# A change to a kernel

A Trainium2 kernel in raw Bass. Each change is traced through the code before it is run; then its result is given, and at the end why.

## The inputs

From the reference program:

~~~python
D_MODEL = 1024
BATCH = 1
SEQ = 1024
DEPTH = 2
GRID_W = 64
N_META = 16
EPS = 1e-6
ATTN_HEADS = 8
ATTN_KV_HEADS = 2
HEAD_DIM = 128
KV_REP = ATTN_HEADS // ATTN_KV_HEADS
ROPE_AXIS_DIM = HEAD_DIM // 2
ROPE_THETA = 10000.0
Q_BLOCK = 128
ATTN_WIDTH = ATTN_HEADS * HEAD_DIM
KV_WIDTH = ATTN_KV_HEADS * HEAD_DIM
S5_WIDTH = D_MODEL
S5_GROUP = 16
S5_GROUPS = S5_WIDTH // S5_GROUP
S5_STATE = 64
EVEN_IN_WIDTH = 2 * ATTN_WIDTH + 2 * KV_WIDTH + 2 * S5_WIDTH
EVEN_SPLITS = (ATTN_WIDTH, ATTN_WIDTH + KV_WIDTH, ATTN_WIDTH + 2 * KV_WIDTH,
               2 * ATTN_WIDTH + 2 * KV_WIDTH, 2 * ATTN_WIDTH + 2 * KV_WIDTH + S5_WIDTH)
MLSTM_WIDTH = 2 * D_MODEL
MLSTM_HEADS = 8
MLSTM_HEAD_V = MLSTM_WIDTH // MLSTM_HEADS
MLSTM_HEAD_QK = MLSTM_HEAD_V // 2
CONV_W = 5
CHUNK = 64
PAD_FRONT = CHUNK - N_META
NEG_BIG = -1e9
N_EVEN = (DEPTH + 1) // 2
N_ODD = DEPTH // 2
kernel_name = 'hybrid_attn_s5_mlstm_encoder'
~~~

The reference program's inputs, by name, type and shape:

~~~text
x: float32 [1, 1024, 1024]
meta_tokens: float32 [16, 1024]
norm_pre: float32 [2, 1024]
norm_post: float32 [2, 1024]
w_in_even: float32 [1, 1024, 4608]
q_norm: float32 [1, 128]
k_norm: float32 [1, 128]
ssm_a_re: float32 [1, 2, 64, 64]
ssm_a_im: float32 [1, 2, 64, 64]
ssm_log_dt: float32 [1, 2, 64]
ssm_b_re: float32 [1, 2, 64, 64, 16]
ssm_b_im: float32 [1, 2, 64, 64, 16]
ssm_c_re: float32 [1, 2, 64, 16, 64]
ssm_c_im: float32 [1, 2, 64, 16, 64]
ssm_d: float32 [1, 1024]
w_glu: float32 [1, 1024, 1024]
b_glu: float32 [1, 1024]
w_out_even: float32 [1, 2048, 1024]
w_in_odd: float32 [1, 1024, 4096]
conv_w: float32 [1, 5, 2048]
conv_b: float32 [1, 2048]
w_q: float32 [1, 8, 256, 128]
w_k: float32 [1, 8, 256, 128]
w_v: float32 [1, 8, 256, 256]
w_igate: float32 [1, 2, 2048, 8]
b_igate: float32 [1, 2, 8]
w_fgate: float32 [1, 2, 2048, 8]
b_fgate: float32 [1, 2, 8]
w_ogate: float32 [1, 2048, 2048]
b_ogate: float32 [1, 2048]
head_norm: float32 [1, 2048]
mlstm_skip: float32 [1, 2048]
w_out_odd: float32 [1, 2048, 1024]
~~~

## The kernel

This version passes the check below. Parts that the changes do not touch are left out, as marked.

~~~python
from contextlib import ExitStack, contextmanager
import math
import numpy as np
import concourse.bass as bass
from concourse import mybir
D = 1024
L = 1040
META = 16
P = 128
KC = D // P
HEADS, KV, HD = 8, 2, 128
G, GP, NS = 64, 16, 64
T = P // GP
CH = L // T
GB = 8
W2 = 2048
MH, MV, MK = 8, 256, 128
# ... lines 18 to 20 left out
Q0, K0 = 0, HEADS * HD
GA0 = K0 + 2 * KV * HD
U0 = GA0 + HEADS * HD
GB0 = U0 + D
TILES = [(i * P, min(P, L - i * P)) for i in range(-(-L // P))]
# ... lines 26 to 33 stand in the diff
ACT = mybir.ActivationFunctionType
ALU = mybir.AluOpType
AX = mybir.AxisListType.X
class Signal:
    def __init__(self, sem, per=1, credit=0):
        self.sem, self.per, self.credit = sem, per, credit
# ... lines 40 to 43 left out
class Steps:
    def __init__(self, eng, sem):
        self.eng, self.sem, self.n, self.base = eng, sem, 0, 0
    def __call__(self, instruction):
        instruction.then_inc(self.sem, 1)
        self.n += 1
        self.eng.wait_ge(self.sem, self.base + self.n)
        return instruction
    def free(self, instruction):
        instruction.then_inc(self.sem, 1)
        self.n += 1
        return instruction
    @contextmanager
    def loop(self, count, per):
        before = self.n
        with self.eng.Fori(0, count) as i:
            self.n, self.base = 0, i * per + before
            yield i
            assert self.n == per, (self.n, per)
        self.n, self.base = before + count * per, 0
def trunk(nc, a, out):
    outer = ExitStack()
    Stage.finished = []
    with outer:
        top = Stage(nc, outer)
# ... lines 69 to 71 left out
        d = dict(
            res=dram("res", L, D), part=dram("part", NT, P, D), u=dram("u", G, GP, T, CH), y=dram("y", G, GP, T, CH),
            q=dram("q", HEADS, P, L), ga=dram("ga", HEADS, P, L), gb=dram("gb", KC, P, L),
            cat=dram("cat", 2 * KC, P, L), v=dram("v", MH, P, NT, MV), xc=dram("xc", 2 * KC, P, L),
# ... lines 76 to 78 left out
        )
        constants(nc, top, a, c)
        with ExitStack() as even:
# ... lines 82 to 88 stand in the diff
                front(nc, a, c, d, h, t, kr, vt)
            t["Z"] = se.sb("Z", [P, CH + 1, 2, G])
            s5_states(nc, c, d, t)
            heads(nc, c, d, kr, vt, t)
            s5_outputs(nc, c, d, t, vt)
# ... lines 94 to 107 left out
class Stage:
# ... lines 109 to 112 left out
    def sb(self, name, shape, dtype=F32):
        Stage.count += 1
        return self.stack.enter_context(self.nc.sbuf_tensor(f"{name}_{Stage.count}", shape, dtype))
    def ps(self, name, columns):
        Stage.count += 1
        return self.stack.enter_context(self.nc.psum_tensor(f"{name}_{Stage.count}", [P, columns], F32))
    def sem(self, name):
        Stage.count += 1
        self.sems.append(self.nc.alloc_semaphore(f"{name}_{Stage.count}"))
        return self.sems[-1]
# ... lines 123 to 134 left out
def rows_of(region):
    return region[:, PO:PO + L]
# ... lines 137 to 140 left out
    c["ident"] = top.sb("ident", [P, P])
    c["ones"] = top.sb("ones", [P, P])
# ... lines 143 to 147 left out
        pt = s.ps("pt", 512)
        loaded, turned = s.sem("params_loaded"), s.sem("turned")
# ... lines 150 to 171 left out
                nc.tensor.transpose(pt[:, 0:NA], ra[0:NA, :], c["ident"][0:NA, 0:NA])
# ... lines 173 to 177 left out
    def __init__(self, nc, s, units, tiles=None):
        assert units % 2 == 0
        self.nc, self.units = nc, units
        self.tiles = tiles or (KC,) * units
# ... lines 182 to 186 left out
        self.steps = s.sem("split_steps")
# ... lines 188 to 195 left out
        do = Steps(gp, self.steps)
# ... lines 197 to 208 left out
    def product(self, pe, i, u, region, x, first=True, last=True, between=None):
# ... lines 210 to 225 left out
ROWS = []
for _m in (112, 112, 128, 112, 112, 128, 112, 112, 112):
    ROWS.append((sum(n for _, n in ROWS), _m))
# ... lines 229 to 236 left out
def project_rows(nc, a, d, c, w_out, cat, layer, tiles, out=None, h=None):
    HK, SL, HQ = KC, 3, KC // 2
    NTL = len(tiles)
# ... lines 240 to 244 left out
    with stage(nc) as s:
# ... lines 246 to 255 left out
        turn = s.ps("turn", 1024)
# ... lines 257 to 266 left out
        stored = [s.sem(f"stored{b}") for b in range(2)]
        scaled, turned = s.sem("rows_scaled"), s.sem("rows_turned")
        hi_done, lo_done = s.sem("h_hi_done"), s.sem("h_lo_done")
        steps = s.sem("dve_steps")
# ... lines 271 to 276 left out
        with nc.Block() as block:
# ... lines 278 to 362 left out
                def turn_rows(t):
                    m = tiles[t][1]
                    pe.wait_ge(scaled, t + 1)
                    if t:
                        pe.wait_ge(lo_done, 2 * t)
                    for k in range(KC):
                        at = (k // 4) * 512 + (k % 4) * m
                        ins = nc.tensor.transpose(turn[:, at:at + m], y[0:m, t % 2, k * P:(k + 1) * P],
                                                  c["ident"][0:m, 0:m])
                        if k % 4 == 3:
                            ins.then_inc(turned, 1)
# ... lines 374 to 467 left out
            def _(dve):
# ... lines 469 to 482 left out
                def make(t):
# ... lines 484 to 497 left out
                    if more:
                        root(t, 1)
                        v.scalar_tensor_tensor(y[0:m, b, :], resid[0:m, b, :], stat[0:m, t, 1, 2:3], gain[0:m, 1, :],
                                               ALU.mult, ALU.mult).then_inc(scaled, 1)
                def lower(t):
                    off, m = tiles[t]
                    for n in range(2):
                        dve.wait_ge(hi_done, 2 * t + n + 1)
                        v.tensor_tensor(h[1][:, 4 * n:4 * n + 4, off:off + m],
                                        turn[:, 512 * n:512 * n + 4 * m].rearrange("p (k t) -> p k t", k=4),
                                        h[0][:, 4 * n:4 * n + 4, off:off + m].bitcast(F32),
                                        ALU.subtract).then_inc(lo_done, 1)
                for t in range(NTL + 1):
                    if t < NTL:
                        make(t)
                    if more and t:
                        lower(t - 1)
def s5_tensors(s):
    t = {}
    t["B"] = s.sb("B", [P, 2, G, GP])
# ... lines 518 to 525 stand in the diff
LN2_HI, LN2_LO = 0.693359375, -2.12194440e-4
PI2_A, PI2_B = 6.28125, 0.0019350051879882812
PI2_C = 2 * math.pi - PI2_A - PI2_B
GIVEN_LOADS = 16 * (6 + T)
def load_given(eng, a, given):
    loaded = given["loaded"]
    for r in range(2):
# ... lines 533 to 535 left out
        eng.dma_start(given["log_dt"][rows, :],
                      a["ssm_log_dt"][r:r + 1, :].broadcast_to([NS, G])).then_inc(loaded, 16)
# ... lines 538 to 547 left out
def complex_table(nc, do, out, tmp, pw, x, sign, groups=GB):
    v, tt = nc.vector, nc.vector.tensor_tensor
# ... lines 550 to 562 left out
def s5_states(nc, c, d, t):
    with stage(nc) as s:
        us = s.sb("us", [P, G, CH])
        table = s.sb("tab", [P, 2, 2, GB, T, GP])
        tmp = s.sb("tmp", [P, 2, GB, T, GP])
# ... lines 568 to 572 left out
        turned = s.flag("turned", per=4, credit=8)
        copied = s.flag("weights_copied", per=4, credit=4)
        summed = s.flag("summed", per=GB, credit=GB)
        stored = s.flag("stored", per=GB, credit=GB)
        steps = s.sem("dve_steps")
        uv = d["u"].rearrange("g p s c -> s p g c")
        with nc.Block() as block:
# ... lines 580 to 627 left out
            def _(act):
                copied.start(act)
                stored.start(act)
                with act.Fori(0, G // GB // 2) as i:
                    for b in range(2):
                        nb = i * 2 + b
                        for m in range(4):
                            turned.wait(act, nb, m + 1)
                            summed.wait(act, nb, 2 * m + 2 - GB)
                            nc.scalar.activation(wl[:, 2 * m:2 * m + 2, :, :].rearrange("p g q m -> p (g q m)"),
                                                 tp[m % 2][:, :], ACT.Copy).then_inc(copied.sem, 1)
                        for g in range(GB):
                            summed.wait(act, nb, g + 1)
                            gg = bass.ds(nb * GB + g, 1)
                            nc.scalar.activation(
                                t["Z"][:, 1:CH + 1, :, gg].rearrange("p c q g -> p q (c g)"),
                                zp[g % 4][:, 0:2 * CH].rearrange("p (q c) -> p q c", q=2),
                                ACT.Copy).then_inc(stored.sem, 1)
# ... lines 646 to 661 stand in the diff
    K = 2 * BACK + GP
    HALF = GB // 2
    NB = G // GB
    with stage(nc) as s:
        us = s.sb("us", [P, 2, GB, CH])
# ... lines 667 to 669 left out
        diag = s.sb("diag", [GP, G, GP])
        table = s.sb("tab", [P, 3, 2, GB, T, GP])
        tmp = s.sb("tmp", [P, 2, GB // 2, T, GP])
# ... lines 673 to 679 stand in the diff
        u_loaded = [s.sem(f"u_loaded{b}") for b in range(2)]
        built, gathered = s.sem("table_built"), s.sem("states_gathered")
# ... lines 682 to 684 left out
        y_stored = [s.sem(f"outputs_stored{b}") for b in range(2)]
        steps = s.sem("dve_steps")
# ... lines 687 to 770 left out
                def mix(n):
                    b = n % 2
                    pe.wait_ge(u_loaded[b], 16 * T * (n // 2 + 1))
                    pe.wait_ge(gathered, 2 * n + 2)
                    pe.wait_ge(windowed[b], 16 * T * (n // 2 + 1))
                    for m in range(GB):
                        at = n * GB + m
                        if at >= 4:
                            pe.wait_ge(y_copied, at - 3)
                        o = yp[at % 4][:, 0:CH]
                        nc.tensor.matmul(o, toe[:, b, m, :], us[:, b, m, :], start=True, stop=False)
                        for q in range(2):
                            last = nc.tensor.matmul(o, table[:, n % 3, q, m].rearrange(flat), rhs[:, b, m, q, :],
                                                    start=False, stop=(q == 1))
                        last.then_inc(done, 1)
# ... lines 786 to 823 left out
SCALE = HD ** -0.5
class UnitWeights:
    def __init__(self, nc, s, tiles, buffers=2):
        self.nc, self.tiles, self.buffers = nc, tiles, buffers
# ... lines 828 to 844 left out
        tiles, b = slice(part * half, (part + 1) * half), u % self.buffers
# ... lines 846 to 850 left out
    def step(self, pe, u, j, k, bank, x, first=True, last=True):
        kc, (off, n) = self.tiles[u], PIECES[j]
# ... lines 853 to 861 left out
GATE_PARTS = [(0, 4, 0), (4, 8, 1), (8, 9, 0)]
# ... lines 863 to 870 left out
def front(nc, a, c, d, h, t, kr, vt):
    NB, NTL, NP = 3, len(ROWS), len(PIECES)
# ... lines 873 to 881 left out
    rest = together[19:]
    copies = [u for u, (kind, _) in enumerate(units) if kind not in "ab"]
    base = {"q": Q0, "k": K0, "v": K0 + KV * HD, "a": GA0, "u": U0, "b": GB0}
# ... lines 885 to 887 left out
    with stage(nc) as s:
# ... lines 889 to 905 left out
        pw = scratch[:, 24 * G:].rearrange("p (e q g) -> p e q g", q=2, g=G)
# ... lines 907 to 909 left out
        pt = s.sb("pt", [P, 2, 4, G])
        reg = [s.ps(f"r{b}", 1536) for b in range(2)]
        bank = s.ps("bank0", 512), s.ps("bank1", 512)
# ... lines 913 to 915 left out
        scaled, turned = s.sem("rows_scaled"), s.sem("rows_turned")
# ... lines 917 to 928 left out
        steps = s.sem("dve_steps")
# ... lines 930 to 937 left out
        with nc.Block() as block:
# ... lines 939 to 983 left out
            def _(pe):
                def turn(n):
                    m = ROWS[n][1]
                    pe.wait_ge(scaled, n + 1)
                    for k in range(KC):
                        if n and k % 4 == 0:
                            pe.wait_ge(hi_done, 2 * n - 1 + k // 4)
                            pe.wait_ge(lo_done, 2 * n - 1 + k // 4)
                        ins = nc.tensor.transpose(bank[k // 4][:, (k % 4) * m:(k % 4 + 1) * m],
                                                  y[0:m, n % 2, k * P:(k + 1) * P], c["ident"][0:m, 0:m])
                        if k % 4 == 3:
                            ins.then_inc(turned, 1)
# ... lines 996 to 1016 left out
                    nc.tensor.matmul(bank[p % 2][:, 0:m], c["ones"][:, :], sq[:, off:off + m],
                                     start=True, stop=True).then_inc(ss, 1)
                def turn_values(n, part):
                    t0, t1, b = GATE_PARTS[part]
                    if part == 0:
                        pe.wait_ge(v_copied, NP * (n + 1))
                        pe.wait_ge(root, NP * (n + 1))
# ... lines 1024 to 1030 stand in the diff
                def turn_c(n):
                    q, k = divmod(n, 2)
                    if n == 0:
# ... lines 1034 to 1049 left out
                            nc.tensor.transpose(bank[0][:, q * G:(q + 1) * G], a_in[:, q, :], c["ident"][0:G, 0:G])
# ... lines 1051 to 1064 left out
            def _(act):
# ... lines 1066 to 1072 left out
                def piece(u, p):
# ... lines 1074 to 1086 left out
                    elif kind in "kq":
# ... lines 1088 to 1093 left out
                        nc.scalar.activation(qg[:, off:off + m], src, ACT.Copy,
                                             scale=c["col"](kind + "_norm", 0)).then_inc(gained, 1)
# ... lines 1096 to 1099 left out
                    elif kind == "v":
# ... lines 1101 to 1104 left out
                        nc.scalar.activation(vf[:, off:off + m], src, ACT.Copy).then_inc(v_copied, 1)
# ... lines 1106 to 1112 left out
                def roots(r, p):
                    off, m = PIECES[p]
                    act.wait_ge(ss, NP * r + p + 1)
                    if p == 0 and r:
                        act.wait_ge(normed, r)
                    nc.scalar.activation(rs[:, off:off + m], bank[p % 2][:, 0:m], ACT.Sqrt, bias=c["eps"][:, :],
# ... lines 1119 to 1127 stand in the diff
                    if u in norm_at:
                        r = norm_at[u]
                        kind, n = units[u]
                        act.wait_ge(normed, r + 1)
                        if kind == "k":
                            nc.scalar.activation(kr[0][:, n, :], resn, ACT.Copy).then_inc(k_hi, 1)
# ... lines 1134 to 1140 left out
                for n in range(NTL + 1):
                    if n < NTL:
                        m = ROWS[n][1]
                        act.wait_ge(loaded[n % NB], sum(16 * (2 if ROWS[i][0] < META else 1)
                                                        for i in range(n % NB, n + 1, NB)))
                        nc.scalar.activation(sqr[0:m, :], xt[0:m, n % NB, :], ACT.Square,
                                             accum_out=stat[0:m, n, 0:1]).then_inc(squared, 1)
                        act.wait_ge(squared, n + 1)
                        nc.scalar.activation(stat[0:m, n, 1:2], stat[0:m, n, 0:1], ACT.Sqrt, bias=c["eps"][0:m, :],
                                             scale=1.0 / D).then_inc(rooted, 1)
# ... lines 1151 to 1179 left out
            def _(dve):
                v = nc.vector
                do = Steps(dve, steps)
                def lower(n):
                    off, m = ROWS[n]
                    for b in range(2):
                        dve.wait_ge(hi_done, 2 * n + b + 1)
                        v.tensor_tensor(h[1][:, 4 * b:4 * b + 4, off:off + m],
                                        bank[b][:, 0:4 * m].rearrange("p (k t) -> p k t", k=4),
                                        h[0][:, 4 * b:4 * b + 4, off:off + m].bitcast(F32),
                                        ALU.subtract).then_inc(lo_done, 1)
# ... lines 1191 to 1202 left out
                def two(o, i0, s1, op0, s2=None, op1=None):
                    do(v.tensor_scalar(o, i0, s1, s2, op0, op1) if op1 is not None else
                       v.tensor_scalar(o, i0, s1, None, op0))
                def tt(o, i0, i1, op):
                    do(v.tensor_tensor(o, i0, i1, op))
# ... lines 1208 to 1261 left out
                while n < T:
# ... lines 1263 to 1270 left out
                    tt(pw[:, n + 1:2 * n + 1, 1, :], pt[:, 0, 0:n, :], pt[:, 1, 0:n, :], ALU.add)
                    n *= 2
                f, r = slice(0, NS), slice(NS, P)
                for e in range(T):
                    do.free(v.tensor_copy(t["pw_in"][f, e, :, :], pw[f, T - 1 - e, :, :]))
# ... lines 1276 to 1285 stand in the diff
                tt(bt[:, 1], b_in[:, 1], g[1], ALU.mult)
                tt(t["B"][:, 0], bt[:, 0], bt[:, 1], ALU.subtract)
                tt(bt[:, 0], b_in[:, 0], g[1], ALU.mult)
                tt(bt[:, 1], b_in[:, 1], g[0], ALU.mult)
# ... lines 1290 to 1305 left out
                def normalise(u):
# ... lines 1307 to 1312 left out
                    for p, (off, m) in enumerate(PIECES):
                        dve.wait_ge(root, NP * r + p + 1)
                        ins = v.reciprocal(rs[:, off:off + m], rs[:, off:off + m])
# ... lines 1316 to 1322 left out
                def gate(u):
# ... lines 1324 to 1329 left out
                for u, (kind, n) in enumerate(units):
                    if kind in "kq":
                        normalise(u)
                    if kind in "ab":
                        gate(u)
                    if kind == "v":
# ... lines 1336 to 1505 stand in the diff
        y = s.sb("y", [P, KC, L])
        yr = [s.sb(n, [P, KC, L], F32R) for n in ("y_hi", "y_lo")]
        yin = s.sb("y_in", [P, 2, T, CH])
        sg, gate, out = s.sb("sigmoid", [P, 2, L]), s.sb("gate", [P, 2, L]), s.sb("out", [P, 2, L])
        reg = [s.ps(f"r{b}", 1536) for b in range(2)]
        yl = [s.sem(f"y_loaded{b}") for b in range(2)]
        gl = [s.sem(f"gate_loaded{b}") for b in range(2)]
        gelu, hid, lod = s.sem("gelu_done"), s.sem("hi_done"), s.sem("lo_done")
        sig = s.flag("sigmoid_done", per=2, credit=2)
        gated = s.flag("gated", per=2, credit=2)
        stored = [s.flag(f"stored{b}", per=16, credit=16) for b in range(2)]
        steps = s.sem("dve_steps")
# ... lines 1518 to 1564 left out
                        act.dma_start(d["cat"][i * 2 + (KC + b)], out[:, b, :]).then_inc(stored[b].sem, 16)
# ... lines 1566 to 1595 left out
def conv_gates(nc, a, c, d, h, weights, listed, count, raw, sz0):
# ... lines 1597 to 1600 left out
    at = {unit: u for u, unit in enumerate(units)}
    with stage(nc) as s:
        wg, bias = s.sb("w_gates", [P, 2 * KC, 104]), s.sb("b_gates", [P, 1])
# ... lines 1604 to 1626 left out
        steps = s.sem("dve_steps")
# ... lines 1628 to 1630 left out
        NP = len(PIECES)
# ... lines 1632 to 1873 left out
    fill, ends, at = {}, {}, 0
# ... lines 1875 to 1886 left out
    later = {}
# ... lines 1888 to 1890 left out
def mlstm_z(nc, a, c, d, h, weights, units, first, hs, raw, sz0):
    LS, WS, FLOOR = 0, 1, 2
    R = 40
# ... lines 1894 to 1896 left out
    NP = len(PIECES)
# ... lines 1898 to 1904 left out
        cols = s.sb("cols", [P, NT, 3, 64])
# ... lines 1906 to 1918 left out
        keep = kt[1][0:R, :, :].rearrange("p t k -> p (t k)")[:, 0:L]
# ... lines 1920 to 1926 left out
        keep_loaded, ones_set = s.sem("keep_loaded"), s.sem("ones_set")
        logged, asked, answered = s.sem("log_done"), s.sem("function_asked"), s.sem("function_done")
        rows_ready, rows_turned, rows_stored = s.sem("rows_ready"), s.sem("rows_turned"), s.sem("rows_stored")
# ... lines 1930 to 1937 left out
        root_done, scaled, turned = s.sem("root_done"), s.sem("h_scaled"), s.sem("h_turned")
# ... lines 1939 to 1942 left out
        steps, asteps = s.sem("dve_steps"), s.sem("act_steps")
# ... lines 1944 to 2055 left out
                def scores(j, t):
                    off, m = TILES[t]
                    if t == 0:
                        pe.wait_ge(qkl, 16 * (j + 1))
                        if j:
                            pe.wait_ge(tails_done, 2 * j)
                    else:
                        pe.wait_ge(sw_done, NT * j + t)
                    nc.tensor.matmul(kq[0:m, 0:m], qk[:, 1, off:off + m], qk[:, 0, off:off + m],
                                     start=True, stop=True).then_inc(kq_done, 1)
# ... lines 2066 to 2085 left out
                def turn(j, n):
                    pe.wait_ge(scaled, 3 * j + n + 1)
                    for t in GROUPS[n]:
                        m = TILES[t][1]
                        for f in range(2):
                            if t < N:
                                dst = hp[:, f * 1024 + t * P:f * 1024 + (t + 1) * P]
                            else:
                                dst = kq[:, f * m:(f + 1) * m]
                            last = nc.tensor.transpose(dst, hs[0:m, t, f * P:(f + 1) * P], c["ident"][0:m, 0:m])
                    last.then_inc(turned, 1)
# ... lines 2097 to 2390 left out
def ogate(nc, a, c, d):
    NP, NO, SLOTS = len(PIECES), 2 * KC, 8
    order = [(0, 0), (1, 0), (0, 1), (1, 1)] + [(o, half) for o in range(2, NO) for half in range(2)]
    at = {unit: u for u, unit in enumerate(order)}
# ... lines 2395 to 2399 left out
        reg = [s.ps(f"r{b}", 1536) for b in range(2)]
# ... lines 2401 to 2403 left out
        taken = [s.sem(f"gated_loaded{b}") for b in range(2)]
        made, stored = s.sem("hh_made"), [s.sem(f"hh_stored{b}") for b in range(2)]
        steps = s.sem("dve_steps")
# ... lines 2407 to 2503 left out
    keep = np.ones((40, L), np.float32)
# ... lines 2505 to 2535 left out
~~~

## The check

Each version is built for the chip and then run in the instruction-level simulator with its race detector on. The run must end, and the outputs must be finite and agree with the reference within bounds. A version can fail by a data race, a semaphore race, a deadlock, NaN or inf, wrong values, a read of memory that it has not written, or a refusal by the build. The simulator fills memory that was never written with NaN and refuses most reads of bytes that still belong to an earlier tile.

## Change 1, to the kernel above

~~~diff
--- before.py
+++ after.py
@@ -26,8 +26,14 @@
 NT = len(TILES)
 PO = 248
 PIECES = [(0, 264), (264, 512), (776, 264)]
-QT = [(0, 120), (120, 120), (240, 112), (352, 120), (472, 112), (584, 112),
-      (696, 120), (816, 112), (928, 112)]
+KEYS = [(i * 116, min(116, L - i * 116)) for i in range(NT)]
+PARTS = [(0, 580, 5, 116), (580, 460, 4, 115)]
+START = (222, 0)
+HALVES = ([(0, 290), (290, 290)], [(0, 460)])
+TOPS = ([0, 116, 232, 512, 628], [0, 116, 232, 348])
+TOP_RUNS = ([(0, 0, 3), (512, 3, 5)], [(0, 0, 4)])
+SPREAD = ([(0, 348), (348, 232)], [(0, 460)])
+SPREAD_AT = (164, 0)
 F32 = mybir.dt.float32
 F32R = mybir.dt.float32r
 I32 = mybir.dt.int32
@@ -82,7 +88,7 @@
             se = Stage(nc, even)
             t = s5_tensors(se)
             kr = se.sb("k_hi", [P, KV, L], F32R), se.sb("k_lo", [P, KV, L], F32R)
-            vt = se.sb("v", [P, NT, KV * HD])
+            vt = se.sb("v", [P, NT, KV, HD + 1])
             with ExitStack() as with_h:
                 sh = Stage(nc, with_h)
                 h = [sh.sb(n, [P, KC, L], F32R) for n in ("h_hi", "h_lo")]
@@ -518,8 +524,7 @@
     t["C"] = s.sb("C", [P, 3, G, GP])
     t["pw_in"] = s.sb("pw_in", [P, T, 2, G])
     t["pw_out"] = s.sb("pw_out", [P, T, 2, G])
-    t["step_re"] = s.sb("step_re", [P, 2, G])
-    t["step_im"] = s.sb("step_im", [P, 2, G])
+    t["step"] = s.sb("step", [P, 4, G])
     t["skip"] = s.sb("skip", [P, G])
     return t
 ROUND = 1.5 * 2.0 ** 23
@@ -646,16 +651,16 @@
 def s5_scan(nc, gp, t, tmp, steps, turns):
     do = Steps(gp, steps)
     tt = nc.gpsimd.tensor_tensor
-    with do.loop(CH // 2, 8) as i:
+    with do.loop(CH // 2, 6) as i:
         for b in range(2):
-            now = t["Z"][:, bass.ds(i * 2 + b, 1), :, :].rearrange("p k q g -> p (k q) g")
+            now = t["Z"][:, bass.ds(i * 2 + b, 1), :, :]
             nxt = t["Z"][:, bass.ds(i * 2 + (b + 1), 1), :, :].rearrange("p k q g -> p (k q) g")
             gp.sem_inc(turns, 1)
-            do.free(tt(tmp[:, 0], now, t["step_re"][:, :, :], ALU.mult))
-            do(tt(tmp[:, 1], now, t["step_im"][:, :, :], ALU.mult))
-            do(tt(tmp[:, 0], tmp[:, 0], tmp[:, 1, ::-1, :], ALU.add))
+            do(tt(tmp[:, :, :, :], now.broadcast_to([P, 2, 2, G]),
+                  t["step"][:, :, :].rearrange("p (o q) g -> p o q g", o=2), ALU.mult))
+            do(tt(nxt, nxt, tmp[:, :, 0, :], ALU.add))
             gp.sem_inc(turns, 1)
-            do(tt(nxt, nxt, tmp[:, 0], ALU.add))
+            do(tt(nxt, nxt, tmp[:, :, 1, :], ALU.add))
 TABLE_STEPS = 4 + 2 * 6
 def s5_outputs(nc, c, d, t, vt):
     BACK = (T - 1) * GP
@@ -673,7 +678,7 @@
         kt = s.sb("kt", [GP, 2, GB, K])
         toe = s.sb("toe", [P, 2, GB, P])
         rhs = s.sb("rhs", [P, 2, GB, 2, CH])
-        ys = vt[:, :, :].rearrange("p t f -> p (t f)")[:, 0:2 * GB * CH].rearrange("p (b g c) -> p b g c", b=2, g=GB)
+        ys = vt[:, :, :, :].rearrange("p t n f -> p (t n f)")[:, 0:2 * GB * CH].rearrange("p (b g c) -> p b g c", b=2, g=GB)
         ends = [s.ps(f"lags{b}", 512) for b in range(2)]
         zero = [s.ps(f"lag_zero{b}", 512) for b in range(2)]
         yp = [s.ps(f"yp{b}", 512) for b in range(4)]
@@ -1024,7 +1029,7 @@
                     elif part == 2:
                         pe.wait_ge(v_out, 3 * n + 1)
                     for i in range(t0, t1):
-                        off, m = TILES[i]
+                        off, m = KEYS[i]
                         last = nc.tensor.transpose(bank[b][0:m, (i - t0) * P:(i - t0 + 1) * P], vf[:, off:off + m],
                                                    c["ident"][:, :])
                     last.then_inc(v_turned, 1)
@@ -1119,9 +1124,9 @@
                                          scale=1.0 / HD).then_inc(root, 1)
                 def values_out(n, part):
                     t0, t1, b = GATE_PARTS[part]
-                    m = TILES[t1 - 1][1]
+                    m = KEYS[t1 - 1][1]
                     act.wait_ge(v_turned, 3 * n + part + 1)
-                    nc.scalar.activation(vt[0:m, t0:t1, n * HD:(n + 1) * HD],
+                    nc.scalar.activation(vt[0:m, t0:t1, n, 0:HD],
                                          bank[b][0:m, 0:(t1 - t0) * P].rearrange("p (t f) -> p t f", f=P),
                                          ACT.Copy).then_inc(v_out, 1)
                 def finish(u):
@@ -1276,10 +1281,10 @@
                     do.free(v.tensor_copy(t["pw_in"][r, e, :, :], pw[r, e, :, :]))
                     do.free(v.tensor_copy(t["pw_out"][f, e, :, :], pw[f, e + 1, :, :]))
                     do.free(v.tensor_copy(t["pw_out"][r, e, :, :], pw[r, T - e, :, :]))
-                do.free(v.tensor_copy(t["step_re"][:, 0, :], pw[:, T, 0, :]))
-                do.free(v.tensor_copy(t["step_re"][:, 1, :], pw[:, T, 0, :]))
-                two(t["step_im"][:, 1, :], pw[:, T, 1, :], -1.0, ALU.mult)
-                do.free(v.tensor_copy(t["step_im"][:, 0, :], pw[:, T, 1, :]))
+                do.free(v.tensor_copy(t["step"][:, 0, :], pw[:, T, 0, :]))
+                do.free(v.tensor_copy(t["step"][:, 3, :], pw[:, T, 0, :]))
+                two(t["step"][:, 1, :], pw[:, T, 1, :], -1.0, ALU.mult)
+                do.free(v.tensor_copy(t["step"][:, 2, :], pw[:, T, 1, :]))
                 dve.wait_ge(bl, 16 * 4)
                 g = [X(21 + q).unsqueeze(2).broadcast_to([P, G, GP]) for q in range(2)]
                 tt(bt[:, 0], b_in[:, 0], g[0], ALU.mult)
@@ -1336,170 +1341,286 @@
                         lower_key(n)
 def heads(nc, c, d, kr, vt, t):
     REP = HEADS // KV
-    NQ = len(QT)
-    ROW = [(i, g, t) for i in range(REP) for g in range(KV) for t in range(NQ)]
-    NR = len(ROW)
+    NU, NB = 2 * HEADS, 3
+    HEAD = [i + g * REP for i in range(REP) for g in range(KV)]
+    WIDE = max(w for _, w, _, _ in PARTS)
+    DONE = [0]
+    for n in range(NU):
+        DONE.append(DONE[-1] + PARTS[n % 2][2])
+    LAST = NU + 2
+    spot = [(n, i) for n in range(NU) for i in range(PARTS[n % 2][2])]
+    mixed_at, turned_at, out_at, turned_in = {}, {}, {}, [0] * (LAST + 2)
+    for w, (n, i) in enumerate(spot):
+        at = (n + 2) * NT + (NT * (i + 1) - 1) // PARTS[n % 2][2]
+        mixed_at.setdefault(at, []).append(w)
+        at += 2
+        while at % NT in (0, NT - 1):
+            at += 1
+        turned_at.setdefault(at, []).append(w)
+        out_at.setdefault(at + 1, []).append(w)
+        for later in range(at // NT, LAST + 2):
+            turned_in[later] = w + 1
+    LOWERED = {0: ((2, 8),), 3: ((1, 0),), 4: ((1, 1), (1, 2)), 5: ((1, 3),), 6: ((1, 4), (1, 5)), 7: ((1, 6),),
+               8: ((1, 7),)}
     with stage(nc) as s:
-        qf = s.sb("q", [P, 2, L])
-        q = s.sb("q_hi", [P, 2, L], F32R), s.sb("q_lo", [P, 2, L], F32R)
-        gate = s.sb("gate", [P, 2, L])
-        prob = s.sb("prob", [P, 2, L])
-        pt = s.sb("prob_t", [P, 2, NT, P])
-        y = s.sb("y", [P, 2, L])
-        mx, sm = s.sb("mx", [P, 2, 3]), s.sb("sm", [P, 2, 2])
+        qf = s.sb("q", [P, L])
+        q = s.sb("q_hi", [P, L], F32R), s.sb("q_lo", [P, L], F32R)
+        gate = s.sb("gate", [P, L])
+        sb = s.sb("prob", [P, NB, NT, WIDE])
+        top, peak = s.sb("top", [P, WIDE]), s.sb("peak", [P, 5])
+        corner = s.sb("corner", [P, WIDE])
+        o_raw, o_row, inv = s.sb("o_raw", [P, 2, HD + 1]), s.sb("o_row", [P, 3, HD]), s.sb("inv", [P, 4])
         scan_tmp = s.sb("scan", [P, 2, 2, G])
-        sreg, treg = s.ps("scores", 1536), s.ps("turned", 1536)
-        op = [s.ps(f"o{b}", 512) for b in range(2)]
-        ql = [s.sem(f"q_loaded{b}") for b in range(2)]
-        gl = [s.sem(f"gate_loaded{b}") for b in range(2)]
+        reg = ([s.ps(f"long{b}", 1024) for b in range(2)], [s.ps(f"short{b}", 512) for b in range(2)])
+        ob = [s.ps(f"o{b}", 512) for b in range(2)]
+        ql, gl, stored = ([s.sem(f"{x}{b}") for b in range(2)] for x in ("q_loaded", "gate_loaded", "y_stored"))
         hid, q_done = s.sem("q_hi_done"), s.sem("q_split")
-        sc, mxd, ex = s.sem("scores_done"), s.sem("max_done"), s.sem("exp_done")
-        nd, tu, tc = s.sem("normalised"), s.sem("prob_turned"), s.sem("turned_copied")
-        pv, yd = s.sem("mixed"), s.sem("y_ready")
-        stored = [s.sem(f"stored{b}") for b in range(2)]
+        sc, kept, raised = s.sem("scores_done"), s.sem("scores_kept"), s.sem("maximum_raised")
+        tt, found, sp_done = s.sem("maximum_turned"), s.sem("maximum_found"), s.sem("maximum_spread")
+        low, ex, ones_set = s.sem("scores_lowered"), s.sem("exp_done"), s.sem("ones_set")
+        pv, taken, got, scaled = s.sem("mixed"), s.sem("rows_taken"), s.sem("sum_inverted"), s.sem("rows_scaled")
+        tu, yd = s.sem("rows_turned"), s.sem("y_ready")
         steps, scan_steps, scan_turns = s.sem("dve_steps"), s.sem("scan_steps"), s.sem("scan_turns")
-        tview = treg[:, :].rearrange("p (b n) -> p b n", b=3)[:, :, 0:3 * P].rearrange("p b (k q) -> p b k q", k=3)
-        LATE = PIECES[-1][0]
+        def region(n, k):
+            return reg[n % 2][(11 * (n // 2) + k) % 2]
+        def columns(n, off):
+            return slice(PARTS[n % 2][0], PARTS[n % 2][0] + PARTS[n % 2][1]) if off else slice(0, PARTS[n % 2][1])
+        def o_slot(w):
+            return ob[w % 2][:, 0:HD + 1]
         with nc.Block() as block:
             @block.sync
             def _(sp):
-                for m in range(HEADS):
-                    i, g = m // KV, m % KV
-                    head = i + g * REP
-                    if m >= KV:
-                        sp.wait_ge(sc, 2 * (m - 1) * NQ)
-                        sp.wait_ge(q_done, m - 1)
-                    sp.dma_start(qf[:, g, :], d["q"][head]).then_inc(ql[g], 16)
-                    if m >= KV:
-                        sp.wait_ge(yd, (m - 1) * NQ)
-                    sp.dma_start(gate[:, g, :], d["ga"][head]).then_inc(gl[g], 16)
+                def load_q(n):
+                    cols = columns(n, 1)
+                    if n >= 2:
+                        sp.wait_ge(q_done, n - 1)
+                    sp.dma_start(qf[:, cols], d["q"][HEAD[n // 2]][:, cols]).then_inc(ql[n % 2], 16)
+                def load_gate(n):
+                    cols = columns(n, 1)
+                    if n >= 2:
+                        sp.wait_ge(stored[n % 2], 16 * (n // 2))
+                    sp.dma_start(gate[:, cols], d["ga"][HEAD[n // 2]][:, cols]).then_inc(gl[n % 2], 16)
+                for n in range(2):
+                    load_q(n)
+                    load_gate(n)
+                load_q(2)
+                load_q(3)
+                for n in range(NU):
+                    if n + 4 < NU:
+                        load_q(n + 4)
+                    cols = columns(n, 1)
+                    sp.wait_ge(yd, DONE[n + 1])
+                    sp.dma_start(d["cat"][HEAD[n // 2]][:, cols], gate[:, cols]).then_inc(stored[n % 2], 16)
+                    if n + 2 < NU:
+                        load_gate(n + 2)
+                for b in range(2):
+                    sp.wait_ge(stored[b], 16 * HEADS)
             @block.gpsimd
             def _(gp):
                 s5_scan(nc, gp, t, scan_tmp, scan_steps, scan_turns)
             @block.tensor
             def _(pe):
-                def scores(n):
-                    i, g, t = ROW[n]
-                    off, m = QT[t]
-                    if t == 0:
-                        pe.wait_ge(q_done, i * KV + g + 1)
-                    if n:
-                        pe.wait_ge(ex, n)
-                    for o, w in PIECES:
+                def scores(n, j):
+                    off, width, tiles, m = PARTS[n % 2]
+                    ko, kn = KEYS[j]
+                    g = n // 2 % KV
+                    if j == 0:
+                        pe.wait_ge(q_done, n + 1)
+                        if n >= 2:
+                            pe.wait_ge(found, n - 1)
+                        if n and turned_in[n - 1]:
+                            pe.wait_ge(yd, turned_in[n - 1])
+                    elif j == 1:
+                        if n >= 2:
+                            pe.wait_ge(low, NT * (n - 1))
+                    else:
+                        pe.wait_ge(kept, NT * n + j - 1)
+                    out = region(n, j)
+                    for o, w in HALVES[n % 2]:
                         for x, z in ((0, 1), (0, 0), (1, 0)):
-                            last = nc.tensor.matmul(sreg[0:m, PO + o:PO + o + w], q[x][:, g, off:off + m],
-                                                    kr[z][:, g, o:o + w], start=(z == 1), stop=(x == 1))
-                        if o:
-                            last.then_inc(sc, 1)
-                def turn(n):
-                    m = QT[ROW[n][2]][1]
-                    pe.wait_ge(nd, n + 1)
-                    if n:
-                        pe.wait_ge(tc, 2 * n)
-                    for k, (ko, kn) in enumerate(TILES):
-                        last = nc.tensor.transpose(tview[0:kn, k // 3, k % 3, 0:m],
-                                                   prob[0:m, n % 2, ko:ko + kn], c["ident"][0:m, 0:m])
-                    last.then_inc(tu, 1)
-                def mix(n):
-                    i, g, t = ROW[n]
-                    m = QT[t][1]
-                    pe.wait_ge(tc, 2 * n + 2)
-                    if n >= 2:
-                        pe.wait_ge(yd, n - 1)
-                    for k, (ko, kn) in enumerate(TILES):
-                        last = nc.tensor.matmul(op[n % 2][:, 0:m], vt[0:kn, k, g * HD:(g + 1) * HD],
-                                                pt[0:kn, n % 2, k, 0:m], start=(k == 0), stop=(k == NT - 1))
-                    last.then_inc(pv, 1)
-                scores(0)
-                for n in range(NR + 1):
-                    if n + 1 < NR:
-                        scores(n + 1)
-                    if n < NR:
-                        turn(n)
-                    if n:
-                        mix(n - 1)
+                            last = nc.tensor.matmul(out[0:kn, START[n % 2] + o:START[n % 2] + o + w],
+                                                    kr[z][:, g, ko:ko + kn], q[x][:, off + o:off + o + w],
+                                                    start=(z == 1), stop=(x == 1))
+                    last.then_inc(sc, 1)
+                def turn_top(n):
+                    off, width, tiles, m = PARTS[n % 2]
+                    pe.wait_ge(kept, NT * n + 8)
+                    pe.wait_ge(raised, (NT - 1) * (n + 1))
+                    out = region(n, NT)
+                    for i in range(tiles):
+                        at = TOPS[n % 2][i]
+                        last = nc.tensor.transpose(out[0:m, at:at + KEYS[0][1]], top[0:KEYS[0][1], i * m:(i + 1) * m],
+                                                   c["ident"][0:KEYS[0][1], 0:KEYS[0][1]])
+                    last.then_inc(tt, 1)
+                def spread(n):
+                    off, width, tiles, m = PARTS[n % 2]
+                    pe.wait_ge(found, n + 1)
+                    pe.wait_ge(kept, NT * (n + 1))
+                    out = region(n, NT + 1)
+                    for o, w in SPREAD[n % 2]:
+                        at = SPREAD_AT[n % 2] + o
+                        last = nc.tensor.matmul(out[0:KEYS[0][1], at:at + w], c["ones"][0:m, 0:KEYS[0][1]],
+                                                corner[0:m, o:o + w], start=True, stop=True)
+                    last.then_inc(sp_done, 1)
+                def mix(n, j):
+                    off, width, tiles, m = PARTS[n % 2]
+                    g = n // 2 % KV
+                    for x in range(j * tiles, (j + 1) * tiles):
+                        i, k = divmod(x, NT)
+                        w = DONE[n] + i
+                        if i == 0:
+                            pe.wait_ge(ex, NT * n + k + 1)
+                        if k == 0 and w >= 2:
+                            pe.wait_ge(taken, w - 1)
+                        kn = KEYS[k][1]
+                        last = nc.tensor.matmul(o_slot(w)[0:m, :], sb[0:kn, n % NB, k, i * m:(i + 1) * m],
+                                                vt[0:kn, k, g, :], start=(k == 0), stop=(k == NT - 1))
+                        if k == NT - 1:
+                            last.then_inc(pv, 1)
+                def turn_rows(w, n):
+                    m = PARTS[spot[w][0] % 2][3]
+                    if n <= NU:
+                        pe.wait_ge(found, n)
+                    pe.wait_ge(scaled, w + 1)
+                    if w:
+                        pe.wait_ge(yd, w)
+                    nc.tensor.transpose(region(n - 1, NT)[:, 0:m], o_row[0:m, w % 3, :],
+                                        c["ident"][0:m, 0:m]).then_inc(tu, 1)
+                pe.wait_ge(ones_set, 1)
+                for n in range(LAST + 1):
+                    for j in range(NT):
+                        if n < NU:
+                            scores(n, j)
+                        if j == 2 and 1 <= n <= NU:
+                            spread(n - 1)
+                        if 2 <= n < LAST:
+                            mix(n - 2, j)
+                        for w in turned_at.get(n * NT + j, ()):
+                            turn_rows(w, n)
+                        if j == 0 and 1 <= n <= NU:
+                            turn_top(n - 1)
             @block.scalar
             def _(act):
-                def leading(m):
-                    g = m % KV
-                    act.wait_ge(ql[g], 16 * (m // KV + 1))
-                    if m >= KV:
-                        act.wait_ge(sc, 2 * (m - 1) * NQ)
-                    nc.scalar.activation(q[0][:, g, :], qf[:, g, :], ACT.Copy).then_inc(hid, 1)
+                def leading(n):
+                    cols = columns(n, 1)
+                    act.wait_ge(ql[n % 2], 16 * (n // 2 + 1))
+                    if n >= 2:
+                        act.wait_ge(sc, NT * (n - 1))
+                    nc.scalar.activation(q[0][:, cols], qf[:, cols], ACT.Copy).then_inc(hid, 1)
+                def keep(n, j):
+                    kn, width = KEYS[j][1], PARTS[n % 2][1]
+                    if j == 0 and n >= NB:
+                        act.wait_ge(pv, DONE[n - NB + 1])
+                    act.wait_ge(sc, NT * n + j + 1)
+                    nc.scalar.activation(sb[0:kn, n % NB, j, 0:width],
+                                         region(n, j)[0:kn, START[n % 2]:START[n % 2] + width],
+                                         ACT.Copy).then_inc(kept, 1)
+                def power(n, j):
+                    kn, width = KEYS[j][1], PARTS[n % 2][1]
+                    act.wait_ge(low, NT * n + j + 1)
+                    nc.scalar.activation(sb[0:kn, n % NB, j, 0:width], sb[0:kn, n % NB, j, 0:width], ACT.Exp,
+                                         scale=SCALE).then_inc(ex, 1)
+                def take_rows(w):
+                    m = PARTS[spot[w][0] % 2][3]
+                    act.wait_ge(pv, w + 1)
+                    nc.scalar.activation(o_raw[0:m, w % 2, :], o_slot(w)[0:m, :], ACT.Copy).then_inc(taken, 1)
+                def scale_rows(w):
+                    m = PARTS[spot[w][0] % 2][3]
+                    act.wait_ge(got, w + 1)
+                    if w >= 3:
+                        act.wait_ge(tu, w - 2)
+                    nc.scalar.activation(o_row[0:m, w % 3, :], o_raw[0:m, w % 2, 0:HD], ACT.Copy,
+                                         scale=inv[0:m, w % 4:w % 4 + 1]).then_inc(scaled, 1)
                 leading(0)
-                for n in range(NR + 1):
-                    if n < NR:
-                        m = QT[ROW[n][2]][1]
-                        act.wait_ge(mxd, n + 1)
-                        if n >= 2:
-                            act.wait_ge(tu, n - 1)
-                        nc.scalar.activation(prob[0:m, n % 2, :], rows_of(sreg)[0:m], ACT.Exp,
-                                             bias=mx[0:m, n % 2, 2:3], scale=SCALE,
-                                             accum_out=sm[0:m, n % 2, 0:1]).then_inc(ex, 1)
-                    if n:
-                        m = QT[ROW[n - 1][2]][1]
-                        act.wait_ge(tu, n)
-                        if n >= 3:
-                            act.wait_ge(pv, n - 2)
-                        nc.scalar.activation(pt[:, (n - 1) % 2, 0:3, 0:m], tview[:, 0, :, 0:m],
-                                             ACT.Copy).then_inc(tc, 1)
-                    if n % NQ == 4 and n // NQ + 1 < HEADS:
-                        leading(n // NQ + 1)
-                    if n > NQ and n % NQ == 3 or n == NR:
-                        m = n // NQ - 1
-                        i, g = m // KV, m % KV
-                        act.wait_ge(yd, (m + 1) * NQ)
-                        act.dma_start(d["cat"][i + g * REP], y[:, g, :]).then_inc(stored[g], 16)
-                for b in range(2):
-                    act.wait_ge(stored[b], 16 * REP)
+                for n in range(LAST + 1):
+                    for j in range(NT):
+                        for w in mixed_at.get(n * NT + j - 1, ()):
+                            take_rows(w)
+                        if n < NU:
+                            keep(n, j)
+                        for back, k in LOWERED.get(j, ()):
+                            if 0 <= n - back < NU:
+                                power(n - back, k)
+                        for w in mixed_at.get(n * NT + j - 1, ()):
+                            scale_rows(w)
+                        if j == 4 and n + 1 < NU:
+                            leading(n + 1)
             @block.vector
             def _(dve):
                 v = nc.vector
                 do = Steps(dve, steps)
-                def rest(m):
-                    g = m % KV
-                    dve.wait_ge(hid, m + 1)
-                    v.tensor_tensor(q[1][:, g, :], qf[:, g, :], q[0][:, g, :].bitcast(F32),
+                def rest(n):
+                    cols = columns(n, 1)
+                    dve.wait_ge(hid, n + 1)
+                    v.tensor_tensor(q[1][:, cols], qf[:, cols], q[0][:, cols].bitcast(F32),
                                     ALU.subtract).then_inc(q_done, 1)
+                def higher(n, j):
+                    kn, width = KEYS[j][1], PARTS[n % 2][1]
+                    dve.wait_ge(kept, NT * n + j + 1)
+                    now = sb[0:kn, n % NB, j, 0:width]
+                    if j == 1:
+                        if n:
+                            dve.wait_ge(tt, n)
+                        v.tensor_tensor(top[0:kn, 0:width], sb[0:kn, n % NB, 0, 0:width], now,
+                                        ALU.max).then_inc(raised, 1)
+                    else:
+                        dve.wait_ge(raised, (NT - 1) * n + j - 1)
+                        v.tensor_tensor(top[0:kn, 0:width], top[0:kn, 0:width], now, ALU.max).then_inc(raised, 1)
+                def find(n):
+                    off, width, tiles, m = PARTS[n % 2]
+                    dve.wait_ge(tt, n + 1)
+                    out = region(n, NT)
+                    for at, i0, i1 in TOP_RUNS[n % 2]:
+                        ins = v.tensor_reduce(peak[0:m, i0:i1],
+                                              out[0:m, at:at + (i1 - i0) * KEYS[0][1]].rearrange(
+                                                  "p (i k) -> p i k", k=KEYS[0][1]), AX, ALU.max)
+                        do.free(ins)
+                    dve.wait_ge(steps, do.base + do.n)
+                    if n:
+                        dve.wait_ge(sp_done, n)
+                    v.tensor_tensor(corner[0:m, 0:width].rearrange("p (i k) -> p i k", k=m),
+                                    c["ident"][0:m, 0:m].unsqueeze(1).broadcast_to([m, tiles, m]),
+                                    peak[0:m, 0:tiles].unsqueeze(2).broadcast_to([m, tiles, m]),
+                                    ALU.mult).then_inc(found, 1)
+                def lower(n, j):
+                    kn, width = KEYS[j][1], PARTS[n % 2][1]
+                    if j == 0:
+                        dve.wait_ge(sp_done, n + 1)
+                    dve.wait_ge(kept, NT * n + j + 1)
+                    x = sb[0:kn, n % NB, j, 0:width]
+                    at = SPREAD_AT[n % 2]
+                    v.tensor_tensor(x, x, region(n, NT + 1)[0:kn, at:at + width], ALU.subtract).then_inc(low, 1)
+                def invert(w):
+                    m = PARTS[spot[w][0] % 2][3]
+                    dve.wait_ge(taken, w + 1)
+                    if w >= 4:
+                        dve.wait_ge(scaled, w - 3)
+                    v.reciprocal(inv[0:m, w % 4:w % 4 + 1], o_raw[0:m, w % 2, HD:HD + 1]).then_inc(got, 1)
+                def out(w, now):
+                    n, i = spot[w]
+                    off, width, tiles, m = PARTS[n % 2]
+                    if i == 0:
+                        dve.wait_ge(gl[n % 2], 16 * (n // 2 + 1))
+                    dve.wait_ge(tu, w + 1)
+                    y = gate[:, off + i * m:off + (i + 1) * m]
+                    v.tensor_tensor(y, y, region(now - 1, NT)[:, 0:m], ALU.mult).then_inc(yd, 1)
+                v.memset(vt[:, :, :, HD:HD + 1], 1.0).then_inc(ones_set, 1)
                 rest(0)
-                for n in range(NR + 2):
-                    b = n % 2
-                    if n < NR:
-                        m = QT[ROW[n][2]][1]
-                        dve.wait_ge(sc, 2 * n + 1)
-                        do.free(v.tensor_reduce(mx[0:m, b, 0:1], rows_of(sreg)[0:m, 0:LATE], AX, ALU.max))
-                        dve.wait_ge(sc, 2 * n + 2)
-                        do(v.tensor_reduce(mx[0:m, b, 1:2], rows_of(sreg)[0:m, LATE:L], AX, ALU.max))
-                        v.tensor_scalar(mx[0:m, b, 2:3], mx[0:m, b, 0:1], mx[0:m, b, 1:2], -SCALE,
-                                        ALU.max, ALU.mult).then_inc(mxd, 1)
-                    if 1 <= n <= NR:
-                        m = QT[ROW[n - 1][2]][1]
-                        dve.wait_ge(tu, n)
-                        if n >= 3:
-                            dve.wait_ge(pv, n - 2)
-                        v.tensor_copy(pt[:, 1 - b, 3:6, 0:m],
-                                      tview[:, 1, :, 0:m])
-                        v.tensor_copy(pt[:, 1 - b, 6:8, 0:m], tview[:, 2, 0:2, 0:m])
-                        v.tensor_copy(pt[0:TILES[-1][1], 1 - b, 8, 0:m],
-                                      tview[0:TILES[-1][1], 2, 2, 0:m]).then_inc(tc, 1)
-                    if n < NR:
-                        m = QT[ROW[n][2]][1]
-                        dve.wait_ge(ex, n + 1)
-                        do(v.reciprocal(sm[0:m, b, 1:2], sm[0:m, b, 0:1]))
-                        v.tensor_scalar(prob[0:m, b, :], prob[0:m, b, :], sm[0:m, b, 1:2], None,
-                                        ALU.mult).then_inc(nd, 1)
-                    if n % NQ == 4 and n // NQ + 1 < HEADS:
-                        rest(n // NQ + 1)
-                    if n >= 2:
-                        i, g, t = ROW[n - 2]
-                        off, m = QT[t]
-                        if t == 0:
-                            dve.wait_ge(gl[g], 16 * (i + 1))
-                            if i:
-                                dve.wait_ge(stored[g], 16 * i)
-                        dve.wait_ge(pv, n - 1)
-                        v.tensor_tensor(y[:, g, off:off + m], op[b][:, 0:m],
-                                        gate[:, g, off:off + m], ALU.mult).then_inc(yd, 1)
+                for n in range(LAST + 1):
+                    for j in range(NT):
+                        if j == 1 and 1 <= n <= NU:
+                            find(n - 1)
+                        for w in mixed_at.get(n * NT + j - 1, ()):
+                            invert(w)
+                        for w in out_at.get(n * NT + j, ()):
+                            out(w, n)
+                        for back, k in LOWERED.get(j, ()):
+                            if 0 <= n - back < NU:
+                                lower(n - back, k)
+                        if n < NU and j:
+                            higher(n, j)
+                        if j == 5 and n + 1 < NU:
+                            rest(n + 1)
 def s5_glu(nc, a, c, d):
     with stage(nc) as s:
         weights = Weights(nc, s, 2)
~~~

### Trace

1. Hunks in order.
 - `QT` becomes `KEYS` (8×116, then 112), `PARTS` (580 = 5×116, 460 = 4×115) and column tables.
 - `vt` becomes `[P, NT, KV, HD+1]`.
 - `step_re`/`step_im` become `step [P,4,G]`.
 - `s5_scan` goes from 8 to 6 steps per trip.
 - `ys` takes a new view of `vt`.
 - `turn_values` and `values_out` use `KEYS`.
 - The step table is filled in a new layout.
 - `heads` is rewritten: 16 units, transposed scores, PSUM `long0/1`, `short0/1`, `o0/1`, about 26 semaphores, stores moved to SP.

2. Values. Parts (0,4), (4,8), (8,9) give `m` = 116, 116, 112. The transposes write `bank[b][0:m]` and `values_out` reads `bank[b][0:m, ...]`, so only written rows are read. The last key tile ends at 928+112 = 1040. `ys` needs 2·8·130 = 2080 of 9·2·129 = 2322 floats. The ones column is written by `v.memset(vt[:, :, :, HD:HD + 1], 1.0)`, and PE starts with `pe.wait_ge(ones_set, 1)`.

3. Scan. `tmp[o,q] = now[q]·step[2o+q]`. The fills give step0 = re, step1 = −im, step2 = im, step3 = re. Then o=0 is re·a − im·b and o=1 is im·a + re·b. Adding `tmp[:, :, 0, :]` and `tmp[:, :, 1, :]` completes both. Three `do` per b make 6 per trip, which matches `do.loop(CH // 2, 6)`. Every `do` waits, so Pool's cores stay ordered. There are still four `turns` increments per trip. The broadcast operand has three free dims at most.

4. PSUM. Long 2×2 banks, short 2×1, o 2×1 make eight.
 - Long scores sit at 222..512 and 512..802, so each matmul stays in one bank.
 - Tops: 0..348 and 512..744; short 0..464.
 - Spread: 164..512 and 512..744.
 - Rows: columns 0:m of bank 0.

5. Region reuse. With h = n//2 the slot is (11h+k)%2. Does `scores(n,0)` hit a live buffer? Its slot is that of k=9 in unit n−2. The code waits `found ≥ n-1` (the top was read) and `yd ≥ turned_in[n-1]` (row transposes of stage n−1 were read). `scores(n,1)` shares the slot of k=10 in n−2 and waits `low ≥ NT*(n-1)`. Later j wait `kept ≥ NT*n+j-1`, meaning j−2 was copied. `turn_top` waits `kept NT*n+8` (slot of k=7); `spread` waits `kept NT*(n+1)` (k=8). `turn_rows` waits `found n` and `yd w`. At stages 17 and 18 `found` is skipped or absent: region(16,9) is the slot of region(14,10). A row turned then has `scaled`, hence `pv`, hence every `ex` of unit 14, hence every `low` of unit 14. Ordered.

6. Row schedule. Long rows finish at steps 1,3,5,7,8; short at 2,4,6,8. Adding 2 and skipping j = 0 and 8 puts long rows 3 and 4 both at j=1 of the next stage, and short rows 2 and 3 likewise. Can the second `turn_rows` stall forever on `yd ≥ w`? It needs the first `out`, on DVE at j=2. Ahead of that DVE has `find` (top turned at j=0), `higher(n,1)` (scores issued earlier in j=1) and, after a short unit, `invert` of the long unit's first row. That row's mix is at j=1, before `turn_rows` in PE order, and ACT reaches `take_rows` at j=2 after only `keep(n,1)`. So `out` is reached. The last row: mixed 17·9+8 = 161, turned 163 = 18·9+1, out 164. All fall inside `range(LAST + 1)` = 0..18.

7. ex and low counts. Stage n lowers (n−2,8) at j=0, then (n−1,0..7) from j=3, so the counts `NT*n+j+1` run in order on DVE and ACT alike. `mix(n-2,1)` for a long part needs `ex` of k=8, made at ACT j=0 of that stage, after `keep(n,0)` whose scores precede it on PE. No cycle. First trip: stage 0 has only scores and `higher`; `find(0)` is at stage 1.

8. SBUF buffers. `keep(n,0)` waits `pv ≥ DONE[n-2]`, so unit n−3 is mixed before its slot is refilled. `top` rows 0:116 are written at j=1 (kn=116) after `tt ≥ n`; j=8 raises only 112 rows. `corner` is rewritten after `sp_done n`. `peak`: the two reduces are followed by `dve.wait_ge(steps, ...)`; the previous reader is ordered through `found`, `spread`, and `lower`'s `sp_done`. `inv` waits `scaled w-3`; `o_row` waits `tu w-2`. `o_raw[w%2]` is refilled by ACT after its own `scale_rows(w-2)`, which waited `got`; `take_rows(w)` waits `pv`, and PE had by then waited `scaled` in `turn_rows(w-2)` or, for a long unit's first row, `raised` in `turn_top`, which follows a later `kept`, so the write follows the read.

9. Loads. `load_q(n)` waits `q_done n-1`. In SP's trip n it comes after `yd DONE[n]` (stage n+2), before `leading(n+4)` at stage n+3. `load_gate(n+2)` waits `stored`, which follows the store of gate n; the column halves are disjoint. ql and gl thresholds 16·(n//2+1) match one DMA per wait. SP ends on `stored ≥ 16*HEADS/…`; correction: each parity has 8 stores and the wait is 16·8. Equal.

10. Arithmetic. `top` is the maximum over key tiles per lane, transposed and reduced per query. Diagonal `corner` times ones gives every key row the same maximum, so any rounding cancels in the ratio. The sum comes from column 128, and `Copy` with scale `inv` divides. `gate` is multiplied in place. Operands: `lower` and `out` each have one PSUM input, all starts at partition 0, and Pool touches none.

11. Space in `heads`, floats per partition. Stage: 1040·4 + 15660 + 580 + 5 + 580 + 258 + 384 + 4 + 256 = 21887. Outer: B 2048, C 3072, pw 2048, step 256, skip 64, Z 131·128 = 16768, k 4160, v 2322 = 30738. Sum 52625 floats = 210500 bytes; ident and ones add 1024, giving 211524. The Trainium skill's SBUF page leaves about 208 KiB, so about 1,300 bytes remain for the other constants. Their lines are left out; `pt[:, 0:NA]` with `NA` at most 128 suggests a column table of about 512 bytes. This looks tight yet sufficient.

12. Weighing. No printed line shows a race, cycle, unwritten read or wrong index. The riskiest new access is `turn_rows` writing into the slot used for the turned maxima; it is closed by `pe.wait_ge(found, n)`, `pe.wait_ge(yd, w)` and the `turned_in` wait in `scores`. The remaining doubt is SBUF space, decided partly by unseen constants. The forecast is a pass, with a build refusal as the next possibility.

Verdict before the run: it passes the check (chance of passing: 77 in 100).

### Result

The version passed the check. It also gave the right result on a Trainium2 chip.

## Why change 1 passed

A near version failed with a data race:

~~~text
PsumBankConflict: PSUM bank conflict (core 0): DVE READ(long1_117) and the earlier Activation READ(long1_117) both use PSUM bank 2, partitions 0-31, and nothing orders them: the earlier instruction is Activation instruction #347 and engine DVE is only synchronized with Activation instructions through #346.
Prior Instruction I-8258 : ACT Activation wait:S[scores_done_130]>=2 out=[dt.float32@prob_109_set+580:[[15660, 116], [1, 580]]] in=[dt.float32@long1_117_set+222:[[1024, 116], [1, 580]], 0, 1, 0] func=ActivationFunctionType.Copy  update:S[scores_kept_131]++1
[cut]
~~~

From that version to this one (the hunks that bear on the fault; 10 others are left out):

~~~diff
--- before.py
+++ after.py
@@ -1430,5 +1436,4 @@
                     else:
                         pe.wait_ge(kept, NT * n + j - 1)
-                        pe.wait_ge(raised, (NT - 1) * n + j - 2)
                     out = region(n, j)
                     for o, w in HALVES[n % 2]:
@@ -1513,4 +1521,8 @@
                     nc.scalar.activation(sb[0:kn, n % NB, j, 0:width], sb[0:kn, n % NB, j, 0:width], ACT.Exp,
                                          scale=SCALE).then_inc(ex, 1)
+                def take_rows(w):
+                    m = PARTS[spot[w][0] % 2][3]
+                    act.wait_ge(pv, w + 1)
+                    nc.scalar.activation(o_raw[0:m, w % 2, :], o_slot(w)[0:m, :], ACT.Copy).then_inc(taken, 1)
                 def scale_rows(w):
                     m = PARTS[spot[w][0] % 2][3]
@@ -1543,8 +1557,7 @@
                 def higher(n, j):
                     kn, width = KEYS[j][1], PARTS[n % 2][1]
-                    dve.wait_ge(sc, NT * n + j + 1)
-                    now = region(n, j)[0:kn, START[n % 2]:START[n % 2] + width]
+                    dve.wait_ge(kept, NT * n + j + 1)
+                    now = sb[0:kn, n % NB, j, 0:width]
                     if j == 1:
-                        dve.wait_ge(kept, NT * n + 1)
                         if n:
                             dve.wait_ge(tt, n)
@@ -1580,9 +1593,9 @@
                 def invert(w):
                     m = PARTS[spot[w][0] % 2][3]
-                    dve.wait_ge(pv, w + 1)
+                    dve.wait_ge(taken, w + 1)
                     if w >= 4:
                         dve.wait_ge(scaled, w - 3)
-                    v.reciprocal(inv[0:m, w % 4:w % 4 + 1], o_slot(w)[0:m, HD:HD + 1]).then_inc(got, 1)
-                def out(w):
+                    v.reciprocal(inv[0:m, w % 4:w % 4 + 1], o_raw[0:m, w % 2, HD:HD + 1]).then_inc(got, 1)
+                def out(w, now):
                     n, i = spot[w]
                     off, width, tiles, m = PARTS[n % 2]
~~~

The easiest break was two engines reading one PSUM bank. The near version's `higher` waited `sc` and read `region(n, j)`, while ACT's `keep` read the same region after the same count. The message shows that pair: I-8258 waits `scores_done_130` >= 2 and copies `long1_117` into `prob_109_set+580`, which is `keep(0, 1)`. The DVE reader is likely `higher(0, 1)`: its ACT wait was `dve.wait_ge(kept, NT * n + 1)`, value 1, which covers only the copy before.

Here `dve.wait_ge(kept, NT * n + j + 1)` and `now = sb[0:kn, n % NB, j, 0:width]` move that read to SBUF after the copy. ACT is then the only reader of the scores in a region, so from j = 2 on `pe.wait_ge(kept, NT * n + j - 1)` suffices for refilling it, without the dropped `raised` wait.

The o banks get the same cure: `take_rows` alone reads them, and `invert` waits `taken` and reads `o_raw`.

The rule is in the message. The PSUM page agrees: a ScalarE read with a VectorE read on one bank and quadrant raised the error on every execute measured, with wrong data mostly returned. That the near version would do this on the chip was not run.

The trace in hindsight. The forecast was right. Step 5 did most of the deciding: its region counts recount correctly. Step 7's "only scores and `higher`" leaves out that stage 0 also runs `keep`, `leading(1)` and `rest(1)`, which changes nothing it concludes. Two gaps remain. No step asks whether ACT and DVE read one bank together; step 8 follows `top` and `o_raw` without saying that `higher` and `invert` now read SBUF, though that is what removes the near version's fault. Step 5's closing argument names unit 14 and so covers stage 17; at stage 18 `region(17,9)` takes the slot of `region(15,10)`, and the same argument holds with unit 15, whose rows are turned there. Step 11 recounts to 52625 floats, 210500 bytes and about 1,300 left, but its end rested on left-out constants and a guess about `NA`; the build settles that doubt.

To carry over. When a kernel lets both ScalarE and VectorE use matmul results, check that no two of their reads of one PSUM bank and quadrant are unordered, since read against read also conflicts. Having one engine copy the bank out and the other wait for that copy and read SBUF closes it.
